# A change to a kernel

A Trainium2 kernel in raw Bass. Each change is traced through the code before it is run; then its result is given, and at the end why.

## The inputs

From the reference program:

~~~python
D_MODEL = 2048
BATCH = 1
SEQ = 256
DEPTH = 1
D_MIX = D_MODEL
D_DIFF = D_MIX // 2
D_HGRN = D_MIX - D_DIFF
DIFF_HEAD_DIM = 128
DIFF_QK_DIM = DIFF_HEAD_DIM // 2
N_DIFF_HEADS = D_DIFF // DIFF_HEAD_DIM
HGRN_HEAD_DIM = 128
N_HGRN_HEADS = D_HGRN // HGRN_HEAD_DIM
HGRN_CHUNK = 64
Q_BLOCK = 128
NUM_BUCKETS = 32
MAX_DISTANCE = 128
N_EXPERTS = 16
N_GROUPS = 4
EXPERTS_PER_GROUP = N_EXPERTS // N_GROUPS
TOP_K = 2
D_EXPERT = D_MODEL // 4
N_MOD = 6
EPS = 1e-6
IN_COLS = 3 * D_DIFF + 4 * D_HGRN
SPLITS = [D_DIFF, 2 * D_DIFF, 3 * D_DIFF, 3 * D_DIFF + D_HGRN, 3 * D_DIFF + 2 * D_HGRN, 3 * D_DIFF + 3 * D_HGRN]
kernel_name = "hybrid_diffattn_hgrn2_groupedmoe_adaln"
_drawn_inputs = setup_inputs
def setup_inputs(seed: int = 0) -> dict:
    key = jax.random.key(seed)
    ks = jax.random.split(key, 24)
    f32 = jnp.float32
    nrm = lambda k, shape, s: jax.random.normal(k, shape, f32) * s
    return {
        "x": nrm(ks[0], (BATCH, SEQ, D_MODEL), 1.0),
        "c": nrm(ks[1], (BATCH, D_MODEL), 1.0),
        "w_in": nrm(ks[2], (DEPTH, D_MODEL, IN_COLS), D_MODEL ** -0.5),
        "w_out": nrm(ks[3], (DEPTH, D_MIX, D_MODEL), D_MIX ** -0.5),
        "attn_norm": 1.0 + nrm(ks[4], (DEPTH, D_MODEL), 0.02),
        "ffn_norm": 1.0 + nrm(ks[5], (DEPTH, D_MODEL), 0.02),
        "w_ada": nrm(ks[6], (DEPTH, D_MODEL, N_MOD * D_MODEL), 0.2 * D_MODEL ** -0.5),
        "b_ada": nrm(ks[7], (DEPTH, N_MOD * D_MODEL), 0.02),
        "lambda_q1": nrm(ks[8], (DEPTH, DIFF_QK_DIM), 0.1),
        "lambda_k1": nrm(ks[9], (DEPTH, DIFF_QK_DIM), 0.1),
        "lambda_q2": nrm(ks[10], (DEPTH, DIFF_QK_DIM), 0.1),
        "lambda_k2": nrm(ks[11], (DEPTH, DIFF_QK_DIM), 0.1),
        "diff_subln": 1.0 + nrm(ks[12], (DEPTH, DIFF_HEAD_DIM), 0.02),
        "hgrn_lb": 1.0 + nrm(ks[13], (DEPTH, D_HGRN), 0.1),
        "hgrn_norm": 1.0 + nrm(ks[14], (DEPTH, HGRN_HEAD_DIM), 0.02),
        "rel_bias": nrm(ks[15], (NUM_BUCKETS, 2 * N_DIFF_HEADS), 0.5),
        "w_router": nrm(ks[16], (D_MODEL, N_EXPERTS), D_MODEL ** -0.5),
        "b_router": nrm(ks[17], (N_EXPERTS,), 0.01),
        "w_gate": nrm(ks[18], (DEPTH, N_EXPERTS, D_MODEL, D_EXPERT), D_MODEL ** -0.5),
        "w_up": nrm(ks[19], (DEPTH, N_EXPERTS, D_MODEL, D_EXPERT), D_MODEL ** -0.5),
        "w_down": nrm(ks[20], (DEPTH, N_EXPERTS, D_EXPERT, D_MODEL), D_EXPERT ** -0.5),
        "final_norm": 1.0 + nrm(ks[21], (D_MODEL,), 0.02),
    }
def setup_inputs(seed=0):
    import zlib
    import numpy as np
    out = dict(_drawn_inputs(seed))
    spreads = {}
    factors = {'attn_norm': 8.0,
     'ffn_norm': 4.635,
     'lambda_q1': 5.792,
     'lambda_k1': 8.0,
     'lambda_q2': 8.0,
     'lambda_k2': 3.996,
     'diff_subln': 8.0,
     'hgrn_norm': 8.0,
     'b_router': 8.0,
     'final_norm': 2.761}
    for name, (base, spread) in spreads.items():
        noise = np.random.default_rng([zlib.crc32(name.encode()), seed]).standard_normal(out[name].shape)
        drawn = base * np.exp(spread * noise) if base else spread * noise
        out[name] = __import__('jax').numpy.asarray(drawn.astype(out[name].dtype))
    for name, factor in factors.items():
        out[name] = (out[name] * factor).astype(out[name].dtype)
    return out
~~~

## The kernel

This version passes the check below. Parts that the changes do not touch are left out, as marked.

~~~python
import math
from contextlib import ExitStack
import numpy as np
# ... lines 4 to 9 stand in the diff
ACT = mybir.ActivationFunctionType
AX = mybir.AxisListType.X
P = 128
D = 2048
SEQ = 256
NT = SEQ // P
KT = D // P
PANEL = 512
NP_D = D // PANEL
# ... lines 19 to 21 left out
NH = D_DIFF // HD
GH = PANEL // HD
NG = NH // GH
# ... lines 25 to 28 left out
NE = 16
NGRP = 4
EPG = NE // NGRP
# ... lines 32 to 34 left out
NPAIR = NE // 2
# ... lines 36 to 48 left out
def shape_constants():
    n = np.arange(P)
    ident = np.eye(P, dtype=np.float32)
    before = (n[:, None] < n[None, :]).astype(np.float32)
    slot = np.broadcast_to(np.tile(np.arange(CAP), 2)[None, :], (P, P)).astype(np.float32)
    rank = np.broadcast_to(np.concatenate([NE - np.arange(NE), NGRP - np.arange(NGRP)])[None, :], (P, NE + NGRP))
    consts = np.concatenate([ident, before, slot, rank.astype(np.float32)], axis=1)
    masks = []
    for half in LEVELS:
# ... lines 58 to 75 left out
        self.eng, self.sem, self.n, self.turns = eng, sem, 0, 0
# ... lines 77 to 85 left out
        self.before, self.per, self.outer = self.n, per, self.turns
# ... lines 87 to 91 left out
def build_program(nc, x, c, w_in, w_out, attn_norm, ffn_norm, w_ada, b_ada, lambda_q1, lambda_k1, lambda_q2,
                  lambda_k2, diff_subln, hgrn_lb, hgrn_norm, rel_bias, w_router, b_router, w_gate, w_up, w_down,
                  final_norm, consts, masks, onehot, out):
    with ExitStack() as ctx:
        def sb(name, shape, dt=F32):
            return ctx.enter_context(nc.sbuf_tensor(name, shape, dt))
# ... lines 98 to 109 stand in the diff
        mean_w = sb("mean_w", [P, P])
        ccol = sb("ccol", [P, KT])
        cact = sb("cact", [P, KT, 32])
        resets = sb("resets", [P, SEQ])
        rows = sb("rows", [N_ROWS, P])
        brows = sb("brows", [64, P])
        cols = sb("cols", [P, N_ROWS])
        bcols = sb("bcols", [P, 64])
        mod = sb("mod", [P, 64])
        a_mul = sb("a_mul", [P, 2 * KT])
        lb = sb("lb", [P, 5, NH])
        lam = sb("lam", [1, 4, QK])
        lams = sb("lams", [1, 8])
        stat = sb("stat", [P, 64])
        count_i = sb("count_i", [1, 2], I32)
        relb = sb("relb", [BUCKETS + 1, 2 * NH])
# ... lines 126 to 131 stand in the diff
        rank16 = cst[:, 3 * P:3 * P + NE]
        rank4 = cst[:, 3 * P + NE:3 * P + NE + NGRP]
        head = ring[:, 4:6, :].rearrange("p a (b n) -> p (a b) n", n=GH * SEQ)
        def hbuf(n):
# ... lines 136 to 139 left out
        slotv = lambda s: ring[:, s, :] if s < 6 else mixT[:, :, :].rearrange("p k t -> p (k t)")
        panelv = lambda s: ring[:, s, :].rearrange("p (k n) -> p k n", n=PANEL)
        dbuf = [work[:, 0:1024], work[:, 1024:2048]]
        zbuf = [work[:, 2048:3072], work[:, 3072:4096]]
        sc_diag = work[:, 4096:5120]
        sc_off = work[:, 5120:5632]
        ohb = work[:, 5632:6656]
        sbuf = work[:, 0:1536].rearrange("p (b s n) -> p b s n", b=2, s=2)
        bias = work[:, 1536:3072].rearrange("p (b s n) -> p b s n", b=2, s=2)
        aT = work[:, 3072:4608].rearrange("p (h n) -> p h n", h=GH)
        odb = work[:, 4608:5632]
        amix = work[:, 5632:6016]
# ... lines 152 to 158 stand in the diff
        xe = work[:, 0:2048].rearrange("p (k s) -> p k s", k=KT)
        ys = work[:, 2048:4096]
        sel = work[:, 4096:4352].rearrange("p (m s) -> p m s", m=NT)
        selg = work[:, 4352:4608].rearrange("p (m s) -> p m s", m=NT)
        selT = work[:, 4608:4864]
# ... lines 164 to 170 stand in the diff
            return rt[:, n:n + w]
        logit = rview(0, 32).rearrange("p (m e) -> p m e", m=NT)
        prob = rview(64, 32).rearrange("p (m e) -> p m e", m=NT)
        pair1 = rview(96, 48).rearrange("p (g q) -> p g q", q=6)
        gsc = rview(144, 8)
        gtmp = rview(152, 8)
        msk4 = rview(160, 8)
        masked = rview(192, 32).rearrange("p (m e) -> p m e", m=NT)
        top1 = rview(224, 32).rearrange("p (m e) -> p m e", m=NT)
# ... lines 180 to 192 stand in the diff
        s_const, mask_ready = sem("constants_set"), sem("masks_ready")
        full = [sem(f"slot{s}_full") for s in range(4)]
        ada_full = [sem(f"slot{s}_full_of_ada") for s in range(2)]
        free = {s: sem(f"slot{s}_free") for s in (0, 2)}
        efull = [sem(f"expert_slot{s}_full") for s in range(7)]
        efree = [sem(f"expert_slot{s}_free") for s in range(7)]
        wr_zeroed = sem("router_padding_set")
        ada_a, ada_b = sem("ada_panel_a_done"), sem("ada_panel_b_done")
# ... lines 201 to 208 left out
        sumsq, var_ready, rstd_ready = sem("sumsq_ready"), sem("variance_ready"), sem("rstd_ready")
# ... lines 210 to 214 left out
        win_done, win_read = sem("w_in_bank_done"), sem("w_in_bank_copied")
# ... lines 216 to 222 left out
        hgrn_out = sem("hgrn_group_out")
        bias_loaded = [sem(f"bias{b}_loaded") for b in range(2)]
        max_ready, p_ready, a_ready = sem("score_max_ready"), sem("probs_ready"), sem("mixed_probs_ready")
        diff_out = sem("diff_group_out")
        wout_done, wout_read = sem("w_out_bank_done"), sem("w_out_bank_read")
        res_ready = sem("residual_chunk_ready")
        wr_loaded = sem("router_loaded")
        rt_pe, rt_act, rt_dve = sem("router_pe"), sem("router_act"), sem("router_dve")
# ... lines 231 to 244 left out
        block = ctx.enter_context(nc.Block())
        ADA0 = 4
        WIN_G, WIN_A = 3 * GH + NT, 2 * GH + NT
        WIN_ALL = NG * (WIN_G + WIN_A)
        AUX_G = 8
        AUX_A = AUX_G + 6 * NG
        AUX_O = AUX_A + 9 * NG
        HX_G = [11, 10]
        HX_A = 6
        hx_base = [NG * n for n in HX_G]
        def w_rows(w, row, col):
            return w[row:row + 8 * P, bass.ds(col, PANEL)].rearrange("(k p) n -> p k n", p=P)
# ... lines 257 to 262 stand in the diff
                sp.sem_inc(signal, GIVEN)
            for m in range(NT):
                sp.dma_start(res[:, m, :], x[m * P:(m + 1) * P, :]).then_inc(s_x, 16)
            small = lambda dst, src: sp.dma_start(dst, src).then_inc(s_small, 16)
            for n, v in enumerate((lambda_q1, lambda_q2, lambda_k1, lambda_k2)):
                small(lam[0:1, n, :], v)
            small(relb[0:BUCKETS, :], rel_bias)
            small(work[0:BUCKETS + 1, 6656 - BIAS_W:6656], onehot)
            small(work[:, 0:len(LEVELS) * P], masks)
            small(stat[:, 8:8 + NE], b_router.rearrange("(o e) -> o e", o=1).to_broadcast([P, NE]))
            def load(w, s, half, col, row=None):
                sp.dma_start(panelv(s), w_rows(w, (half if row is None else row) * 8 * P, col)).then_inc(full[s], 16)
            with sp.Fori(0, ADA0) as i:
                for pair, done in ((0, ada_a), (1, ada_b)):
                    col = (2 * i + pair) * PANEL
                    sp.wait_ge(free[2 * pair], GIVEN + i)
                    load(w_ada, 2 * pair, 0, col)
                    sp.wait_ge(done, GIVEN + i)
                    load(w_ada, 2 * pair + 1, 1, col)
            with sp.Fori(0, NG) as i:
                for t, (wcol, nbanks) in enumerate(((COL_FH, 0), (COL_QH, GH), (COL_IH, 2 * GH), (COL_GH, 2 * GH + NT))):
                    n = 4 * i + t
                    sp.wait_ge(free[2], GIVEN + ADA0 + n)
                    load(w_in, 2, 0, wcol + i * PANEL)
                    if t == 0:
                        sp.wait_ge(ada_b, GIVEN + ADA0)
                    sp.wait_ge(win_done, GIVEN + WIN_G * i + nbanks)
                    load(w_in, 3, 1, wcol + i * PANEL)
            for n, col in enumerate((2 * D, 5 * D)):
                sp.dma_start(gates_bc[:, n * D:(n + 1) * D], b_ada[0:1, col:col + D].to_broadcast([P, D])).then_inc(s_bload, 16)
            with sp.Fori(0, NG) as j:
                for t, (wcol, nbanks) in enumerate(((COL_QD, 0), (COL_KD, GH), (COL_VD, 2 * GH))):
                    n = ADA0 + 4 * NG + 3 * j + t
                    sp.wait_ge(free[2], GIVEN + n)
                    load(w_in, 2, 0, wcol + j * PANEL)
# ... lines 298 to 318 stand in the diff
                    return w[bass.ds(e + a, 1), rows, :].rearrange("o p n -> (o p) n")
                kin = lambda w, q, a: pick(w, a, slice(q * 4 * P, (q + 1) * 4 * P)).rearrange("(k p) n -> p k n", p=P)
                dst = lambda s, a: slotv(s).rearrange("p (e k n) -> p e k n", e=2, k=4)[:, a]
                kdn = lambda q, a: pick(w_down, a, slice(q * P, (q + 1) * P))
                dsd = lambda s, a: slotv(s).rearrange("p (e n) -> p e n", e=2)[:, a]
                plan = [(w_gate, 0, 0, efree[0], n), (w_gate, 1, 1, up_done, n), (w_gate, 2, 2, efree[2], 2 * n),
                        (w_gate, 3, 3, efree[3], n), (w_up, 0, 4, efree[4], 2 * n), (w_up, 1, 5, y_done, NP_D * n),
# ... lines 326 to 333 stand in the diff
                    else:
                        sp.wait_ge(released, value)
                    for a in range(2):
                        if w is None:
# ... lines 338 to 344 stand in the diff
            sp.wait_ge(routed, 1)
            most = sp.value_load(count_i[0:1, 0:1], min_val=0, max_val=SEQ)
            with sp.If(most > CAP):
                with sp.Fori(1, ROUNDS) as r:
                    with sp.Fori(0, NPAIR) as i:
                        expert_loads(r * NPAIR + i, 2 * i, False)
            for m in range(NT):
                for a, at in enumerate((slice(0, D // 2), slice(D // 2, D))):
                    sp.wait_ge(out_ready, 2 * m + a + 1)
                    sp.dma_start(out[m * P:(m + 1) * P, at], res[:, m, at]).then_inc(out_saved, 16)
            sp.wait_ge(out_saved, 16 * 2 * NT)
        @block.gpsimd
        def _(pool):
# ... lines 358 to 363 left out
            pool.dma_start(bias_rows.ap(), work[0:2 * NH, 6656:6656 + BIAS_W]).then_inc(brow_saved, 16)
            def load_ada(n, col):
                for s, used in ((0, free[0]), (1, ada_a)):
                    pool.wait_ge(used, GIVEN + n)
                    pool.dma_start(panelv(s), w_rows(w_ada, s * 8 * P, col)).then_inc(ada_full[s], 16)
            pool.wait_ge(full[2], 16 * (ADA0 + 1))
            with pool.Fori(0, NG) as i:
                ch.enter(i, 1)
                for t in range(3):
                    load_ada(ADA0 + 4 * i + t, 3 * D + (4 * i + t) * PANEL)
                pool.wait_ge(b_ready, i + 1)
                for lv, n in enumerate(LEVELS[1:] + [P]):
# ... lines 376 to 378 left out
                    if n < P:
# ... lines 380 to 382 left out
                        if n < CHUNK:
                            pool.tensor_tensor(d4[:, :, 0, :], ref, b4[:, :, 0, :], ALU.subtract)
                            pool.tensor_tensor(d4[:, :, 1, :], b4[:, :, 1, :], ref, ALU.subtract).then_inc(d_ready, 1)
                        else:
                            pool.tensor_tensor(d4[:, :, 0, :], ref, b4[:, :, 0, :], ALU.subtract).then_inc(d_ready, 1)
# ... lines 388 to 403 left out
            with pool.Fori(0, NG) as j:
                for h in range(GH):
                    if h < 3:
                        load_ada(ADA0 + 4 * NG + 3 * j + h, (8 + 3 * j) * PANEL if h == 0 else (8 + h + 11 * j) * PANEL)
                    if h == 0:
                        pool.wait_ge(hgrn_out, GIVEN + NG)
# ... lines 410 to 417 left out
        def _(pe):
            def mm(o, lhsT, rhs, start=True, stop=True):
                return pe.matmul(o, lhsT, rhs, start=start, stop=stop)
# ... lines 421 to 424 left out
            mm(hx[1][0:2 * NH, 0:BIAS_W], relb[:, :], work[0:BUCKETS + 1, 6656 - BIAS_W:6656]).then_inc(pre_t, 1)
            pe.wait_ge(lam_ready, 1)
            mm(hx[0][:, 0:1], ones[0:1, :], lams[0:1, 4:5]).then_inc(pre_t, 1)
# ... lines 428 to 439 left out
            def ada(n, s, filled, done):
                pe.wait_ge(ada_copied, GIVEN + n)
                for half in range(2):
                    pe.wait_ge(full[s + half], filled)
# ... lines 444 to 447 left out
                    ins.then_inc(done if half else free[s], 1)
# ... lines 449 to 453 left out
            def ada_spread(row, use):
                pe.wait_ge(aux_read, GIVEN + use)
                mm(aux[:, :], ones[:, :], arow[row]).then_inc(aux_full, 1)
            def project_T(filled, banks, hooks, first=False):
                for half in range(2):
                    pe.wait_ge(full[2 + half], filled)
                    wp = panelv(2 + half)
                    order = [(k, b) for k in range(8) for b in range(GH)] if half == 0 else \
# ... lines 462 to 464 left out
                    for at, (k, b) in enumerate(order):
# ... lines 466 to 471 left out
                        if half and k == 7:
                            ins.then_inc(win_done, 1)
                        elif half == 0 and at == len(order) - 1:
                            ins.then_inc(free[2], 1)
# ... lines 476 to 479 left out
            def project(filled, banks, hooks):
                for half in range(2):
                    pe.wait_ge(full[2 + half], filled)
                    wp = panelv(2 + half)
                    order = [(k, m) for k in range(8) for m in range(NT)] if half == 0 else \
                            [(k, m) for m in range(NT) for k in range(8)]
                    for at, (k, m) in enumerate(order):
# ... lines 487 to 490 left out
                        if half and k == 7:
                            ins.then_inc(win_done, 1)
                        elif half == 0 and at == len(order) - 1:
                            ins.then_inc(free[2], 1)
# ... lines 495 to 533 left out
            with pe.Fori(0, NG) as i:
# ... lines 535 to 538 left out
                def turn_ada(t, use):
                    pe.wait_ge(ada_a, GIVEN + ADA0 + 4 * i + t + 1)
                    ada_columns(t % 2, use)
                def outputs(h):
# ... lines 543 to 550 left out
                    mm(o[:, P:SEQ], vv[:, 1, :], sc_diag[:, h * SEQ + P:(h + 1) * SEQ], start=False).then_inc(hx_full[b], 1)
# ... lines 552 to 556 left out
                for t in range(4):
                    filled = 16 * (ADA0 + 4 * i + t + 1)
                    if t == 2:
                        project(filled, panels[t], beside[t])
                    else:
                        project_T(filled, panels[t], beside[t], t == 0)
                norm_sums([HX_G[b] * i + 9 - b for b in range(2)], u0 + 3, zbuf[0])
                turn_ada(3, u0 + 5)
            def scores(j, h):
                for s in range(2):
                    pe.wait_ge(hx_read[s], GIVEN + hx_base[s] + HX_A * j + h)
                for s in range(2):
                    r = slice(s * QK, (s + 1) * QK)
                    q, k = heads(qd)[r, h, :], heads(kd)[r, h, :]
                    mm(hx[s][:, 0:SEQ], q[:, P:SEQ], k)
                    mm(hx[s][:, SEQ:SEQ + P], q[:, 0:P], k[:, 0:P]).then_inc(hx_full[s], 1)
# ... lines 573 to 578 left out
            with pe.Fori(0, NG) as j:
                w0 = WIN_G * NG + WIN_A * j
                a0 = AUX_A + 9 * j
                panels = [[w0] * 4, [w0 + b + 1 for b in range(4)], [w0 + GH + b + 1 for b in range(NT)]]
                def turn_ada(t, use):
                    pe.wait_ge(ada_a, GIVEN + ADA0 + 4 * NG + 3 * j + t + 1)
                    ada_spread(t % 2, use)
                for t in range(3):
                    filled = 16 * (ADA0 + 4 * NG + 3 * j + t + 1)
                    if t == 0:
                        project_T(filled, panels[t], [])
                    elif t == 1:
                        project_T(filled, panels[t], [nop, lambda: turn_ada(0, a0), nop, nop, nop, lambda: turn_ada(1, a0 + 1)])
                    else:
                        pe.wait_ge(win_read, GIVEN + w0 + 2 * GH)
                        scores(j, 0)
                        project(filled, panels[t], [
# ... lines 596 to 599 left out
                for h in range(GH):
                    b = h % 2
                    pe.wait_ge(aux_read, GIVEN + a0 + 4 + h)
                    pe.wait_ge(hx_read[b], GIVEN + hx_base[b] + HX_A * j + 4 + h // 2)
                    vv = toks(vd)[:, :, h * HD:(h + 1) * HD]
                    o = hx[b]
                    mm(o[:, 0:P], vv[:, 0, :], aT[:, h, 0:P])
# ... lines 607 to 639 stand in the diff
            for q in range(KT // 2):
                for k in range(2):
                    for m in range(NT):
                        ins = pe.transpose(bank[q][:, k * SEQ + m * P:k * SEQ + (m + 1) * P],
# ... lines 644 to 646 left out
            for k in range(KT):
                q = k // 2
                pe.wait_ge((xt_a, xt_v)[q % 2], 4 + q // 2 + 1)
                ins = mm(bank[0][32 * (k % 4):32 * (k % 4) + 32, 0:SEQ], wr[:, k, :], h2T[:, k, :], start=k < 4, stop=k >= KT - 4)
            ins.then_inc(rt_pe, 1)
# ... lines 652 to 654 left out
            ins.then_inc(rt_pe, 1)
            pe.wait_ge(chosen_ready, 1)
            mm(bank[2][:, 0:NE], before, chosen[:, 0, :])
            mm(bank[2][:, NE:2 * NE], ones[:, :], chosen[:, 0, :], stop=False)
            mm(bank[2][:, NE:2 * NE], before, chosen[:, 1, :], start=False)
            mm(bank[2][:, 2 * NE:3 * NE], ones[:, :], chosen[:, 0, :], stop=False)
            mm(bank[2][:, 2 * NE:3 * NE], ones[:, :], chosen[:, 1, :], start=False).then_inc(rt_pe, 1)
            def experts(n, r):
                half = [slice(0, CAP), slice(CAP, P)]
                pe.wait_ge(sel_ready, n + r + 1)
                def gather(j):
                    b = j % 2
                    pe.wait_ge(m_read[b], GIVEN + 3 * n + j // 2)
                    for kk in range(4):
                        k = 4 * j + kk
                        for m in range(NT):
                            ins = mm(hx[b][:, kk * P:(kk + 1) * P], xn2[:, m, k * P:(k + 1) * P], sel[:, m, :],
# ... lines 672 to 678 left out
                def expert_part(o, q, s, filled, done):
                    pe.wait_ge(efull[s], filled)
                    wp = slotv(s).rearrange("p (e k n) -> p e k n", e=2, k=4)
                    for kk in range(4):
                        k = 4 * q + kk
                        for e in range(2):
                            ins = mm(o[half[e], :], xe[:, k, half[e]], wp[:, e, kk, :], start=k == 0, stop=k == KT - 1)
                    ins.then_inc(done if q == 3 else efree[s], 1)
# ... lines 687 to 705 left out
                for f, s in enumerate((2, 3, 4, 5)):
                    pe.wait_ge(efull[s], 32 * (2 * n + 2))
                    wp = ring[:, s, :].rearrange("p (e n) -> p e n", e=2)
# ... lines 709 to 717 left out
                pe.wait_ge(y_gated, NP_D * n + NP_D)
                for m in range(NT):
                    for dc in range(NP_D):
                        if m:
                            pe.wait_ge(sc_read, GIVEN + 8 * n + dc + 1)
                        mm(pw[dc][:, :], selT[:, m * P:(m + 1) * P], ys[:, dc * PANEL:(dc + 1) * PANEL]).then_inc(sc_done, 1)
# ... lines 724 to 732 left out
        def _(act):
# ... lines 734 to 745 left out
            for m in range(NT):
                act.activation(xn[:, m, :], res[:, m, :], ACT.Square, accum_out=stat[:, m:m + 1]).then_inc(sumsq, 1)
            act.wait_ge(pre_t, 1)
            act.activation(cols[:, :], aux[:, 0:N_ROWS], ACT.Copy).then_inc(pre_v, 1)
# ... lines 750 to 752 left out
            act.activation(bcols[:, :], acc[:, 0:64], ACT.Copy).then_inc(pre_v, 1)
            act.wait_ge(pre_t, 3)
            act.activation(work[0:2 * NH, 6656:6656 + BIAS_W], hx[1][0:2 * NH, 0:BIAS_W], ACT.Copy).then_inc(brow_ready, 1)
# ... lines 756 to 760 left out
            act.activation(stat[:, 4:5], hx[0][:, 0:1], ACT.Copy, scale=-1.0).then_inc(pre_v, 1)
            for q in range(0, KT // 2, 2):
                act.wait_ge(xt_full, q + 1)
                act.activation(hT[:, 2 * q:2 * q + 2, :].rearrange("p k t -> p (k t)"), pw[q % 4][:, :], ACT.Copy).then_inc(xt_a, 1)
            def copy_row(done, value):
                act.wait_ge(done, GIVEN + value)
                act.activation(arow[0], acc[:, :], ACT.Copy).then_inc(ada_copied, 1)
# ... lines 768 to 777 left out
            def copy_banks(w0, dst):
                for b in range(GH):
                    act.wait_ge(win_done, GIVEN + w0 + b + 1)
                    act.activation(dst[:, b * SEQ:(b + 1) * SEQ], pw[b][:, 0:SEQ], ACT.Copy).then_inc(win_read, 1)
            def copy_queries(w0, dst):
                for b in range(GH):
                    act.wait_ge(win_done, GIVEN + w0 + b + 1)
                    act.activation(dst[:, b * SEQ:(b + 1) * SEQ].rearrange("p (c n) -> p c n", n=P),
                                   backwards(pw[b][:, 0:SEQ]), ACT.Copy, scale=float(QK) ** -0.5).then_inc(win_read, 1)
            def copy_values(w0, dst):
                for m in range(NT):
                    act.wait_ge(win_done, GIVEN + w0 + m + 1)
                    act.activation(toks(dst)[:, m, :], pw[m][:, :], ACT.Copy).then_inc(win_read, 1)
            def head_outputs(used, dst, square):
                for h in range(GH):
                    b = h % 2
                    act.wait_ge(hx_full[b], used[b] + h // 2 + 1)
                    at = slice(h * SEQ, (h + 1) * SEQ)
                    act.activation(dst[:, at], hx[b][:, 0:SEQ], ACT.Copy)
                    act.activation(square[:, at], hx[b][:, 0:SEQ], ACT.Square).then_inc(hx_read[b], 1)
            def rstd(read, n, src, dst):
                act.wait_ge(aux_read, GIVEN + read)
# ... lines 800 to 802 left out
            with act.Fori(0, NG) as i:
                w0 = WIN_G * i
                act.wait_ge(hgrn_out, GIVEN + i)
# ... lines 806 to 812 left out
                for lv, n in enumerate(LEVELS[1:] + [P]):
# ... lines 814 to 817 left out
                    elif n == CHUNK:
# ... lines 819 to 826 left out
                    if lv == 4:
                        copy_values(w0 + 2 * GH, vh)
                head_outputs([HX_G[b] * i + 9 - b for b in range(2)], ohb, zbuf[0])
                copy_banks(w0 + 2 * GH + NT, gh)
# ... lines 831 to 837 stand in the diff
                act.wait_ge(diff_out, GIVEN + j)
                copy_queries(w0, qd)
                copy_banks(w0 + GH, kd)
                def probs_forward(h):
                    act.wait_ge(aux_full, a0 + 4 + h)
                    act.activation(aT[:, h, :].rearrange("p (c n) -> p c n", n=P), backwards(aux[:, 0:3 * P]),
                                   ACT.Copy).then_inc(aux_read, 1)
                for h in range(GH):
                    act.wait_ge(max_ready, GH * j + h + 1)
                    for s in range(2):
                        for q, (at, n) in enumerate(((0, SEQ), (SEQ, P))):
# ... lines 849 to 855 left out
                copy_values(w0 + 2 * GH, vd)
                act.wait_ge(a_ready, GH * j + GH)
                head_outputs([hx_base[b] + HX_A * j + 4 for b in range(2)], odb, osq_d)
                rstd(a0 + 9, NG + j, rs_d, rs_d)
# ... lines 860 to 870 stand in the diff
                act.wait_ge(xt_full, KT // 2 + q + 1)
                for k in (2 * q, 2 * q + 1):
                    ins = act.activation(h2T[:, k, :], bank[q][:, (k % 2) * SEQ:(k % 2 + 1) * SEQ], ACT.Identity,
                                         scale=a_mul[:, KT + k:KT + k + 1], bias=mod[:, 2 * KT + k:2 * KT + k + 1])
                ins.then_inc(xt_a, 1)
            act.wait_ge(wout_read, NT * NP_D)
            act.dma_start(fnorm, final_norm.rearrange("(o d) -> o d", o=1).to_broadcast([P, D])).then_inc(fn_loaded, 16)
            act.wait_ge(rt_pe, 1)
            act.activation(lt, bank[0][:, 0:SEQ], ACT.Copy).then_inc(rt_act, 1)
            act.wait_ge(rt_dve, 1)
            act.activation(prob, prob, ACT.Exp).then_inc(rt_act, 1)
            def experts(n):
                for j in (0, 2):
                    act.wait_ge(m_full[0], 3 * n + j // 2 + 1)
                    for kk in range(4):
                        k = 4 * j + kk
                        ins = act.activation(xe[:, k, :], hx[0][:, kk * P:(kk + 1) * P], ACT.Identity,
# ... lines 888 to 890 left out
                act.activation(selT, hx[0][:, 0:SEQ], ACT.Copy).then_inc(m_read[0], 1)
# ... lines 892 to 894 left out
                act.activation(hidT[:, :, :], hx[1][:, :].rearrange("p (f s) -> p f s", f=FT), ACT.Copy).then_inc(m_read[1], 1)
# ... lines 896 to 904 left out
            for m in range(NT):
                act.activation(xn2[:, m, :], res[:, m, :], ACT.Square, accum_out=stat[:, m:m + 1]).then_inc(sumsq, 1)
        @block.vector
        def _(dve):
# ... lines 909 to 914 left out
            dve.memset(pos[:, :, :], -1.0)
            dve.memset(gate[:, :, :], 0.0)
# ... lines 917 to 920 left out
            dve.wait_ge(sumsq, NT)
            ts(stat[:, 2:4], stat[:, 0:2], 1.0 / D, EPS, ALU.mult, ALU.add).then_inc(var_ready, 1)
            dve.wait_ge(s_small, 16 * 17)
            dve.tensor_copy(msk[:, :, :].rearrange("p l n -> p (l n)"), work[:, 0:len(LEVELS) * P]).then_inc(mask_ready, 1)
# ... lines 925 to 927 left out
            for m in range(NT):
                ts(xn[:, m, :], res[:, m, :], stat[:, 2 + m:3 + m], None, ALU.mult).then_inc(xn_ready, 1)
            dve.wait_ge(pre_v, 1)
            lbc = cols[:, ROW_LB:ROW_LB + NH]
            tt(lb[:, 0, :], lbc, lbc, ALU.subtract).then_inc(pre_d, 1)
# ... lines 933 to 938 left out
            stt(lams[0:1, 4:5], lams[0:1, 2:3], LAMBDA_INIT, lams[0:1, 3:4], ALU.add, ALU.subtract).then_inc(lam_ready, 1)
# ... lines 940 to 946 left out
            for q in range(1, KT // 2, 2):
                dve.wait_ge(xt_full, q + 1)
                dve.tensor_copy(hT[:, 2 * q:2 * q + 2, :].rearrange("p k t -> p (k t)"), pw[q % 4][:, :]).then_inc(xt_v, 1)
            def sum_columns(use, col):
                dve.wait_ge(aux_full, use + 1)
                part = aux[:, :].rearrange("p (q n) -> p q n", q=4)
                dve.reduce_sum(mod[:, bass.ds(col, 4)], part, axis=AX).then_inc(aux_read, 1)
            def sum_panel(n, row, posted, parts=range(4)):
                for part in parts:
                    half = part // 2
                    if part == 0:
                        dve.wait_ge(aux_full, posted)
                    if part % 2 == 0:
                        dve.wait_ge(ada_full[half], 16 * (n - ADA0 + 1))
                    for k in range(part % 2 * 4, part % 2 * 4 + 4):
                        kk = 8 * half + k
                        if kk == 0:
                            ins = ts(arow[row], panelv(half)[:, k, :], ccol[:, kk:kk + 1], None, ALU.mult)
                        else:
                            ins = stt(arow[row], panelv(half)[:, k, :], ccol[:, kk:kk + 1], arow[row], ALU.mult, ALU.add)
                        if k < 7:
                            ch.link(ins)
                        elif half == 0:
                            ins.then_inc(free[0], 1)
                            dve.wait_ge(free[0], GIVEN + n + 1)
                        else:
                            ins.then_inc(ada_a, 1)
# ... lines 974 to 988 left out
            with dve.Fori(0, NG) as i:
# ... lines 990 to 1034 left out
                for level in range(1, 8):
# ... lines 1036 to 1038 left out
                    if level < 5:
                        sum_panel(n0 + 2, 0, u0 + 1, [level - 1])
# ... lines 1041 to 1043 left out
                sum_panel(n0 + 3, 1, u0 + 2)
                for q in range(2):
                    dve.wait_ge(aux_full, u0 + 4 + q)
                    ts(dbuf[0][:, q * PANEL:(q + 1) * PANEL], aux[:, :], EPS, None, ALU.add).then_inc(aux_read, 1)
# ... lines 1048 to 1057 left out
                ch.link(tt(ohb, ohb, dbuf[1], ALU.mult))
                tt(mixT[:, bass.ds(NH + GH * i, GH), :].rearrange("p h t -> p (h t)"), ohb, gh, ALU.mult).then_inc(hgrn_out, 1)
                ch.leave(NG)
            dve.wait_ge(s_bload, 32)
            def add_gate(use, col):
# ... lines 1063 to 1068 stand in the diff
                n0 = ADA0 + 4 * NG + 3 * j
                sum_panel(n0, 0, a0)
                sum_panel(n0 + 1, 1, a0)
                add_gate(a0, 3 * j * PANEL)
                sum_panel(n0 + 2, 0, a0 + 1)
                add_gate(a0 + 1, (3 * j + 1) * PANEL)
# ... lines 1075 to 1087 left out
                def mixed(h):
# ... lines 1089 to 1094 left out
                    for q, (at, n) in enumerate(((0, SEQ), (SEQ, P))):
                        ch.step(ts(amix[:, at:at + n], sbuf[:, b, 1, at:at + n], hstat[:, b, 5 + 2 * q:6 + 2 * q], None, ALU.mult))
                    ch.wait()
                    for q, (at, n) in enumerate(((0, SEQ), (SEQ, P))):
# ... lines 1099 to 1102 left out
                add_gate(a0 + 2, (3 * j + 2) * PANEL)
# ... lines 1104 to 1107 left out
                for q in range(2):
                    dve.wait_ge(aux_full, a0 + 8 + q)
                    ts(rs_d[:, q * PANEL:(q + 1) * PANEL], aux[:, :], EPS, None, ALU.add).then_inc(aux_read, 1)
                dve.wait_ge(or_ready, NG + j + 1)
                for b in range(2):
                    dve.wait_ge(hx_read[b], GIVEN + hx_base[b] + HX_A * (j + 1))
# ... lines 1114 to 1125 stand in the diff
                if q:
                    dve.wait_ge(res_ready, q)
# ... lines 1128 to 1135 stand in the diff
            dve.wait_ge(rstd_ready, 2)
            dve.wait_ge(res_ready, NT * NP_D)
            ts(xn2[:, 0, :], res[:, 0, :], stat[:, 2:3], None, ALU.mult).then_inc(xn_ready, 1)
            for q in range(1, KT // 2, 2):
# ... lines 1140 to 1148 left out
            dve.wait_ge(rt_pe, 2)
            br = stat[:, 8:8 + NE].rearrange("p (o e) -> p o e", o=1).to_broadcast([P, NT, NE])
            parts = bank[1][:, 0:NT * P].rearrange("p (m q n) -> p m n q", m=NT, q=4)[:, :, 0:NE, :]
# ... lines 1152 to 1154 left out
            tt(prob, logit, spread(m2, NE), ALU.subtract).then_inc(rt_dve, 1)
# ... lines 1156 to 1158 left out
            ch.link(tt(prob, prob, spread(rs, NE), ALU.mult))
# ... lines 1160 to 1175 left out
            r16 = rank16.rearrange("p (o e) -> p o e", o=1).to_broadcast([P, NT, NE])
            for best, value in ((top1, v1), (top2, v2)):
                ch.link(dve.reduce_max(value, masked, axis=AX))
                ch.link(tt(t16, masked, spread(value, NE), ALU.is_equal))
# ... lines 1180 to 1193 left out
            dve.wait_ge(rt_pe, 3)
# ... lines 1195 to 1206 left out
            def experts(n, e, ch):
# ... lines 1208 to 1224 left out
                for dc in range(NP_D):
                    dve.wait_ge(y_done, NP_D * n + dc + 1)
# ... lines 1227 to 1229 left out
                for q in range(NT * NP_D):
# ... lines 1231 to 1233 left out
                    tt(res[:, m, at], pw[dc][:, :], res[:, m, at], ALU.add).then_inc(sc_read, 1)
# ... lines 1235 to 1257 left out
            dve.wait_ge(sumsq, 2 * NT + NT * NP_D)
# ... lines 1259 to 1261 left out
            for m in range(NT):
                for at in (slice(0, D // 2), slice(D // 2, D)):
                    stt(res[:, m, at], res[:, m, at], stat[:, 2 + m:3 + m], fnorm[:, at], ALU.mult, ALU.mult).then_inc(out_ready, 1)
# ... lines 1265 to 1284 left out
~~~

## The check

Each version is built for the chip and then run in the instruction-level simulator with its race detector on. The run must end, and the outputs must be finite and agree with the reference within bounds. A version can fail by a data race, a semaphore race, a deadlock, NaN or inf, wrong values, a read of memory that it has not written, or a refusal by the build. The simulator fills memory that was never written with NaN and refuses most reads of bytes that still belong to an earlier tile.

## Change 1, to the kernel above

~~~diff
--- before.py
+++ after.py
@@ -4,6 +4,7 @@
 import concourse.bass as bass
 from concourse import mybir
 F32 = mybir.dt.float32
+F32R = mybir.dt.float32r
 I32 = mybir.dt.int32
 U8 = mybir.dt.uint8
 ALU = mybir.AluOpType
@@ -98,12 +99,9 @@
         def sem(name):
             return ctx.enter_context(nc.semaphore(name))
         SLOT = 8 * PANEL
-        ring = sb("ring", [P, 6, SLOT])
         res = sb("res", [P, NT, D])
-        hT = sb("hT", [P, KT, SEQ])
         mixT = sb("mixT", [P, KT, SEQ])
         gates_bc = sb("gates_bc", [P, 2 * D])
-        work = sb("work", [P, 7168])
         cst = sb("cst", [P, 3 * P + NE + NGRP])
         msk = sb("msk", [P, len(LEVELS), P], U8)
         ones = sb("ones", [P, P])
@@ -126,6 +124,19 @@
         nhalf = sb("nhalf", [P, 1])
         hstat = sb("hstat", [P, 2, 8])
         waiter = sb("waiter", [1, 2 * len(LEVELS)])
+        pos = sb("pos", [P, NT, NE + 2])
+        gate = sb("gate", [P, NT, NE + 2])
+        arow0 = sb("arow0", [P, PANEL])
+        with ExitStack() as shared:
+            ring = shared.enter_context(nc.sbuf_tensor("ring", [P, 6, SLOT], F32))
+            hT = shared.enter_context(nc.sbuf_tensor("hT", [P, KT, SEQ], F32))
+            work = shared.enter_context(nc.sbuf_tensor("work", [P, 7168], F32))
+        sb("ring_slots_0_to_3", [P, 4, SLOT])
+        w_part0 = sb("w_parts_even", [P, 2, 4, PANEL], F32R)
+        mix_hgrn = sb("mix_parts_hgrn", [P, 2, KT // 2, SEQ], F32R)
+        mix_diff = sb("mix_parts_attention", [P, 2, KT // 2, SEQ], F32R)
+        w_part1 = sb("w_parts_odd", [P, 2, 4, PANEL], F32R)
+        w_part = [w_part0, w_part1]
         ident = cst[:, 0:P]
         before = cst[:, P:2 * P]
         slot_id = cst[:, 2 * P:3 * P]
@@ -152,7 +163,8 @@
         osq_d = work[:, 0:1024]
         rs_d = work[:, 5632:6656]
         tmp = work[:, 4608:5120]
-        arow = [sb("arow", [P, PANEL])[:, :], work[:, 6656:7168]]
+        squares = [work[:, 4096:4608], work[:, 5632:6144], work[:, 6144:6656]]
+        arow = [arow0[:, :], work[:, 6656:7168]]
         xn = mixT[:, :, :].rearrange("p k t -> p (k t)").rearrange("p (m n) -> p m n", m=NT)
         xn2 = hT[:, :, :].rearrange("p k t -> p (k t)").rearrange("p (m n) -> p m n", m=NT)
         h2T = mixT
@@ -164,7 +176,7 @@
         hid = work[:, 4864:5376]
         hidT = work[:, 5376:5888].rearrange("p (f s) -> p f s", f=FT)
         fnorm = gates_bc[:, 0:D]
-        wr = work[:, 0:KT * 32].rearrange("p (k e) -> p k e", k=KT)
+        wr = work[:, 5120:5120 + KT * 32].rearrange("p (k e) -> p k e", k=KT)
         lt = work[:, KT * 32:KT * 32 + SEQ]
         rt = work[:, 1024:1536]
         def rview(n, w):
@@ -180,13 +192,13 @@
         top2 = rview(256, 32).rearrange("p (m e) -> p m e", m=NT)
         t16 = rview(288, 32).rearrange("p (m e) -> p m e", m=NT)
         chosen = rview(320, 32).rearrange("p (m e) -> p m e", m=NT)
-        pos = sb("pos", [P, NT, NE + 2])
-        gate = sb("gate", [P, NT, NE + 2])
         bias_rows = nc.dram_tensor("bias_rows", (2 * NH, BIAS_W), F32, kind="Internal")
         bank = [ctx.enter_context(nc.psum_tensor(f"bank{b}", [P, PANEL], F32)) for b in range(8)]
         pw = bank[0:4]
         acc, aux = bank[4], bank[5]
         hx = bank[6:8]
+        mix_high, mix_low = sem("mix_high_parts"), sem("mix_low_parts")
+        w_high, w_low, w_used = sem("w_out_high_parts"), sem("w_out_low_parts"), sem("w_out_parts_used")
         s_x = sem("x_loaded")
         s_small = sem("vectors_loaded")
         s_bload = sem("gate_bias_loaded")
@@ -257,6 +269,13 @@
         GIVEN = 1
         given = [free[0], free[2], ada_a, ada_b, win_done, win_read, ada_copied, aux_read, hgrn_out, diff_out,
                  hid_ready, sc_read] + hx_read + m_read
+        def w_slot(n, q):
+            return (0 if n == 2 else 2) + q // 2
+        def w_filled(n, q):
+            return 16 * (ADA0 + 1) if n == 2 else 16 * (ADA0 + 7 * NG + (n + 1 if n < 2 else 3))
+        def w_released(at):
+            n, q = (at + 2) // 4, (at + 2) % 4
+            return NT * (n + 1) if q == 3 else 3 * n + q - 1
         @block.sync
         def _(sp):
             for signal in given:
@@ -298,21 +317,21 @@
                     sp.wait_ge(win_done, GIVEN + WIN_G * NG + WIN_A * j + nbanks)
                     load(w_in, 3, 1, wcol + j * PANEL)
             n = ADA0 + 4 * NG + 3 * NG
-            for t in range(2):
-                sp.wait_ge(free[2], GIVEN + n + t)
-                load(w_out, 2, 1, t * PANEL)
-                if t == 0:
-                    sp.wait_ge(win_done, GIVEN + WIN_ALL)
-                else:
-                    sp.wait_ge(wout_done, NT)
-                load(w_out, 3, 0, t * PANEL)
+            sp.wait_ge(free[2], GIVEN + n)
+            load(w_out, 2, 1, 0)
+            sp.wait_ge(win_done, GIVEN + WIN_ALL)
+            load(w_out, 3, 0, 0)
+            sp.wait_ge(free[2], GIVEN + n + 1)
+            load(w_out, 2, 1, PANEL)
+            sp.wait_ge(w_low, 2)
+            load(w_out, 3, 0, PANEL)
             sp.wait_ge(free[0], GIVEN + n + 2)
             load(w_out, 0, 1, 2 * PANEL)
             sp.wait_ge(ada_a, GIVEN + n + 2)
             load(w_out, 1, 0, 2 * PANEL)
-            sp.wait_ge(free[2], GIVEN + n + 2)
+            sp.wait_ge(w_low, 4)
             load(w_out, 2, 1, 3 * PANEL)
-            sp.wait_ge(wout_done, 2 * NT)
+            sp.wait_ge(w_low, 6)
             load(w_out, 3, 0, 3 * PANEL)
             def expert_loads(n, e, first):
                 def pick(w, a, rows):
@@ -326,8 +345,8 @@
                         (w_up, 2, 6, efree[6], n), (w_up, 3, 1, efree[1], n + 1),
                         (None, 0, 2, efree[2], 2 * n + 1), (None, 1, 3, gate_done, n + 1),
                         (None, 2, 4, efree[4], 2 * n + 1), (None, 3, 5, efree[5], n + 1)]
-                before_first = [(free[0], GIVEN + n_slot0), (wout_done, 3 * NT), (free[2], GIVEN + n_slot0),
-                                (wout_done, 4 * NT), (sumsq, NT + NT * NP_D), (diff_out, GIVEN + NG), (rt_pe, 1)]
+                before_first = [(w_low, 8), (w_low, 10), (w_low, 12), (w_low, 14), (wout_done, 4 * NT),
+                                (wout_done, 4 * NT), (rt_pe, 1)]
                 for k, (w, q, s, released, value) in enumerate(plan):
                     if first and k < len(before_first):
                         sp.wait_ge(*before_first[k])
@@ -338,7 +357,6 @@
                             sp.dma_start(dsd(s, a), kdn(q, a)).then_inc(efull[s], 16)
                         else:
                             sp.dma_start(dst(s, a), kin(w, q, a)).then_inc(efull[s], 16)
-            n_slot0 = ADA0 + 7 * NG + 3
             expert_loads(0, 0, True)
             with sp.Fori(1, NPAIR) as i:
                 expert_loads(i, 2 * i, False)
@@ -607,33 +625,42 @@
                     mm(o[:, P:SEQ], vv[:, 0, :], aT[:, h, P:2 * P], stop=False)
                     mm(o[:, P:SEQ], vv[:, 1, :], aT[:, h, 2 * P:3 * P], start=False).then_inc(hx_full[b], 1)
                 norm_sums([hx_base[b] + HX_A * j + 4 for b in range(2)], a0 + 7, osq_d)
-            def out_project(n, s, filled, read):
+            def out_first_half():
                 pe.wait_ge(win_read, GIVEN + WIN_ALL)
-                pe.wait_ge(wout_read, read)
-                for half in range(2):
-                    pe.wait_ge(full[s + half], filled)
-                    if half:
-                        pe.wait_ge(diff_out, GIVEN + NG)
-                    else:
-                        pe.wait_ge(hgrn_out, GIVEN + NG)
-                    wp = panelv(s + half)
-                    order = [(k, m) for k in range(8) for m in range(NT)] if half == 0 else \
-                            [(k, m) for m in range(NT) for k in range(8)]
-                    for at, (k, m) in enumerate(order):
-                        kk = k if half else 8 + k
-                        ins = mm(pw[2 * (n % 2) + m][:, :], mixT[:, kk, m * P:(m + 1) * P], wp[:, k, :],
-                                 start=half == 0 and k == 0, stop=half == 1 and k == 7)
-                        if half and k == 7:
-                            ins.then_inc(wout_done, 1)
-                        elif half == 0 and at == len(order) - 1:
-                            ins.then_inc(free[s], 1)
+                pe.wait_ge(full[2], 16 * (used + 1))
+                pe.wait_ge(hgrn_out, GIVEN + NG)
+                for k in range(8):
+                    for m in range(NT):
+                        ins = mm(pw[m][:, :], mixT[:, 8 + k, m * P:(m + 1) * P], panelv(2)[:, k, :], start=k == 0, stop=False)
+                ins.then_inc(free[2], 1)
+            def out_quarter(n, q):
+                at = 4 * n + q - 2
+                w = w_part[at % 2]
+                mix = mix_diff if q >= 2 else mix_hgrn
+                pe.wait_ge(mix_low, 2 if q >= 2 else 1)
+                if q == 0:
+                    pe.wait_ge(wout_read, 2 * n - 2) if n > 1 else None
+                pe.wait_ge(w_high, at + 1)
+                pe.wait_ge(w_low, at + 1)
+                order = [(k, m) for m in range(NT) for k in range(4)] if q == 3 else [(k, m) for k in range(4) for m in range(NT)]
+                for k, m in order:
+                    kk = 4 * (q % 2) + k
+                    for part, (a, b) in enumerate(((0, 0), (0, 1), (1, 0))):
+                        ins = mm(pw[2 * (n % 2) + m][:, :], mix[:, a, kk, m * P:(m + 1) * P], w[:, b, k, :],
+                                 start=q == 0 and k == 0 and part == 0, stop=q == 3 and k == 3 and part == 2)
+                    if q == 3 and k == 3:
+                        ins.then_inc(wout_done, 1)
+                if q < 3:
+                    ins.then_inc(w_used, 1)
             used = ADA0 + 7 * NG
-            for t in range(2):
-                out_project(t, 2, 16 * (used + t + 1), 0)
-                pe.wait_ge(ada_a, GIVEN + used + t + 1)
-                ada_spread(t, AUX_O + t)
-            out_project(2, 0, 16 * (ADA0 + 1), 2)
-            out_project(3, 2, 16 * (used + 3), 4)
+            for n in range(NP_D):
+                if n == 0:
+                    out_first_half()
+                for q in range(2 if n == 0 else 0, 4):
+                    out_quarter(n, q)
+                if n < 2:
+                    pe.wait_ge(ada_a, GIVEN + used + n + 1)
+                    ada_spread(n, AUX_O + n)
             pe.wait_ge(xn_ready, 2 * NT)
             pe.wait_ge(aux_read, GIVEN + AUX_O + 2)
             pe.wait_ge(wout_read, 8)
@@ -831,7 +858,10 @@
                 act.wait_ge(g_clamped, i + 1)
                 act.activation(zbuf[1], zbuf[1], ACT.Exp, scale=-1.0).then_inc(g_exp, 1)
                 rstd(AUX_G + 6 * i + 5, i, dbuf[0], dbuf[1])
+            def split_high(high, source, done):
+                act.activation(high, source, ACT.Copy).then_inc(done, 1)
             act.wait_ge(hgrn_out, GIVEN + NG)
+            split_high(mix_hgrn[:, 0, :, :], mixT[:, KT // 2:KT, :], mix_high)
             with act.Fori(0, NG) as j:
                 w0 = WIN_G * NG + WIN_A * j
                 a0 = AUX_A + 9 * j
@@ -860,11 +890,25 @@
             act.wait_ge(diff_out, GIVEN + NG)
             act.wait_ge(wr_zeroed, 1)
             act.dma_start(wr[:, :, 0:NE], w_router.rearrange("(k p) e -> p k e", p=P)).then_inc(wr_loaded, 16)
-            for q in range(NT * NP_D):
+            def square_chunk(q):
                 n, m = q // NT, q % NT
                 act.wait_ge(res_ready, q + 1)
-                act.activation(ring[:, 4, q * PANEL:(q + 1) * PANEL], res[:, m, n * PANEL:(n + 1) * PANEL], ACT.Square,
+                if q >= len(squares):
+                    act.wait_ge(sumsq, NT + q + 1 - len(squares))
+                act.activation(squares[q % len(squares)], res[:, m, n * PANEL:(n + 1) * PANEL], ACT.Square,
                                accum_out=stat[:, 52 + m * NP_D + n:53 + m * NP_D + n]).then_inc(sumsq, 1)
+            split_high(mix_diff[:, 0, :, :], mixT[:, 0:KT // 2, :], mix_high)
+            for at in range(4 * NP_D - 2):
+                n, q = (at + 2) // 4, (at + 2) % 4
+                act.wait_ge(full[w_slot(n, q)], w_filled(n, q))
+                if at >= 2:
+                    act.wait_ge(wout_done if at % 4 == 3 else w_used, w_released(at - 2))
+                split_high(w_part[at % 2][:, 0, :, :], panelv(w_slot(n, q))[:, 4 * (q % 2):4 * (q % 2) + 4, :], w_high)
+                if n and q == 2:
+                    for m in range(NT):
+                        square_chunk(NT * (n - 1) + m)
+            for m in range(NT):
+                square_chunk(NT * (NP_D - 1) + m)
             act.wait_ge(rstd_ready, 2)
             act.activation(xn2[:, 1, :], res[:, 1, :], ACT.Copy, scale=stat[:, 3:4]).then_inc(xn_ready, 1)
             for q in range(0, KT // 2, 2):
@@ -1063,6 +1107,10 @@
                 dve.wait_ge(aux_full, use + 1)
                 g = gates_bc[:, bass.ds(col, PANEL)]
                 tt(g, aux[:, :], g, ALU.add).then_inc(aux_read, 1)
+            def split_low(low, source, high, done):
+                tt(low, source, high.bitcast(F32), ALU.subtract).then_inc(done, 1)
+            dve.wait_ge(mix_high, 1)
+            split_low(mix_hgrn[:, 1, :, :], mixT[:, KT // 2:KT, :], mix_hgrn[:, 0, :, :], mix_low)
             with dve.Fori(0, NG) as j:
                 ch.enter(j, PER_DIFF)
                 a0 = AUX_A + 9 * j
@@ -1114,12 +1162,11 @@
                 stt(mixT[:, bass.ds(GH * j, GH), :].rearrange("p h t -> p (h t)"), odb, cols[:, ROW_SUB:ROW_SUB + 1],
                     rs_d, ALU.mult, ALU.mult).then_inc(diff_out, 1)
                 ch.leave(NG)
-            dve.memset(work[:, 0:KT * 32], 0.0).then_inc(wr_zeroed, 1)
+            dve.wait_ge(diff_out, GIVEN + NG)
+            dve.memset(work[:, 5120:5120 + KT * 32], 0.0).then_inc(wr_zeroed, 1)
             ch.link(tt(mod[:, 2 * KT:4 * KT], mod[:, 2 * KT:4 * KT], bcols[:, 2 * KT:4 * KT], ALU.add))
             ch.link(stt(a_mul[:, KT:2 * KT], mod[:, 3 * KT:4 * KT], 1.0, cols[:, ROW_FN:ROW_FN + KT], ALU.add, ALU.mult))
-            for t in range(2):
-                sum_panel(ADA0 + 7 * NG + t, t, AUX_O)
-            for q in range(NT * NP_D):
+            def out_chunk(q):
                 n, m = q // NT, q % NT
                 at = slice(n * PANEL, (n + 1) * PANEL)
                 dve.wait_ge(wout_done, q + 1)
@@ -1128,8 +1175,28 @@
                 tt(tmp, pw[2 * (n % 2) + m][:, :], gates_bc[:, at], ALU.mult).then_inc(wout_read, 1)
                 dve.wait_ge(wout_read, q + 1)
                 tt(res[:, m, at], res[:, m, at], tmp, ALU.add).then_inc(res_ready, 1)
-                if q in (1, 3):
-                    add_gate(AUX_O + q // 2, (6 + q // 2) * PANEL)
+            for at in range(4 * NP_D - 2):
+                n, q = (at + 2) // 4, (at + 2) % 4
+                if at == 0:
+                    dve.wait_ge(mix_high, 2)
+                    split_low(mix_diff[:, 1, :, :], mixT[:, 0:KT // 2, :], mix_diff[:, 0, :, :], mix_low)
+                dve.wait_ge(w_high, at + 1)
+                if at >= 2:
+                    dve.wait_ge(wout_done if at % 4 == 3 else w_used, w_released(at - 2))
+                split_low(w_part[at % 2][:, 1, :, :], panelv(w_slot(n, q))[:, 4 * (q % 2):4 * (q % 2) + 4, :],
+                          w_part[at % 2][:, 0, :, :], w_low)
+                if at < 8:
+                    if at < 2:
+                        sum_panel(ADA0 + 7 * NG, 0, AUX_O, [2 * at, 2 * at + 1])
+                    elif at < 6:
+                        sum_panel(ADA0 + 7 * NG + 1, 1, AUX_O, [at - 2])
+                if n and q == 1:
+                    for m in range(NT):
+                        out_chunk(NT * (n - 1) + m)
+                    if n <= 2:
+                        add_gate(AUX_O + n - 1, (5 + n) * PANEL)
+            for m in range(NT):
+                out_chunk(NT * (NP_D - 1) + m)
             dve.wait_ge(sumsq, NT + NT * NP_D)
             ch.link(dve.reduce_sum(stat[:, 0:2], stat[:, 52:60].rearrange("p (m n) -> p m n", m=NT), axis=AX))
             ts(stat[:, 2:4], stat[:, 0:2], 1.0 / D, EPS, ALU.mult, ALU.add).then_inc(var_ready, 1)
~~~

### Trace

**Step 1, the hunks.**
- F32R is defined.
- `ring`, `hT` and `work` move into `shared`, which closes; five tensors are then allocated: four ring slots, `w_part0`, `mix_hgrn`, `mix_diff`, `w_part1`. `pos`, `gate` and `arow0` move ahead of them.
- `squares` is three pieces of `work`; `wr` moves to `work[5120:5632]`.
- Five semaphores are added, with the helpers `w_slot`, `w_filled` and `w_released`.
- SP: w_out loads and first expert loads wait on `w_low` or `wout_done`.
- PE: n=0's first half stays fp32; the other fourteen quarters use three float32r products.
- ACT writes high parts and DVE low parts; ada sums, residual chunks and squares are interleaved between them.

**Step 2, addresses.** Per partition, `ring` is 98304 bytes, `hT` 16384 and `work` 28672, 143360 together. Afterwards 65536 + 4×16384 = 131072 are taken, so the peak does not grow. With stack allocation `w_part0` lies on slot 4, `mix_hgrn` on slot 5, `mix_diff` on `hT`, and `w_part1` on `work[0:4096]`. The tail `work[4096:7168]` belongs to no live tensor. Would a later `sb` land there? The three known later ones were moved ahead, and none is printed after `w_part1`.

**Step 3, does the early split destroy live data?** ACT does `act.wait_ge(hgrn_out, GIVEN + NG)` and writes slot 5 before the attention loop. Slot 5 is entries 4 to 7 of `head`. The last HGRN reader, `tt(mixT..., ohb, gh, ...)`, posts `hgrn_out`. Whether `qd`, `kd`, `vd` lie in entries 0 to 3 is in the omitted lines 136 to 139. This remains the one open overlap.

For the other three, ACT passes `diff_out >= GIVEN + NG` first. By then the V projection has read `hT`, PE has read `aT`, the head tensors and `osq_d`, and DVE has finished with `rs_d`. The printed chain `win_done`, `win_read`, `hx_full`, `aux_read`, `diff_out` orders those reads before the writes.

**Step 4, same-engine reads on DVE.** The Trainium skill's VectorE page warns that its pipeline drain does not make a read after write safe. `split_low` for `mix_hgrn` reads `mixT` written by DVE. It waits on `mix_high >= 1`, raised by ACT only after all `hgrn_out` increments. The `mix_diff` split waits on `mix_high >= 2`, behind `diff_out`. The `wr` memset crosses `odb`; its added `dve.wait_ge(diff_out, GIVEN + NG)` orders it behind the final `stt`.

**Step 5, slots and fills.** at=0 is (n,q)=(0,2), at=1 is (0,3), at=2 is (1,0), at=6 is (2,0), at=13 is (3,3). Slots 2 and 3 were filled used=ADA0+7NG times, so n=0 and n=1 need used+1 and used+2 fills, and n=3 needs used+3. Slot 0's `full` is at ADA0 and needs ADA0+1 for n=2; Pool posts `ada_full` instead. `w_filled` gives exactly these. q<2 pairs `mixT[8+kk]` with row half 1, and q>=2 pairs `mixT[kk]` with half 0, as loaded.

**Step 6, releasing the parts.** `w_used` reaches 1 at at=0, then 2, 3, 4 at at=2, 3, 4, then 5 at at=6. `w_released` gives 1 for (0,2), 2 for (1,0), 4 for (1,2), 5 for (2,0). For at=3 the waited quarter is at=1, q=3, through `wout_done >= 2`, selected by `at % 4 == 3`. At at=13 the quarter is at=11, value 9, which is correct. The last matmul carries the increment, and the TensorE page says matmuls complete in program order.

**Step 7, reloading slots.** Slot 3 for n=1 waits for `w_low >= 2`, after at=0 and 1 read it. Slots 2 and 3 for n=3 wait for 4 and 6. The first expert loads wait for 8, 10, 12 and 14: at 6–7, 8–9, 10–11, 12–13. DVE raises `w_low` after `w_high`, so ACT's read is covered too. Slots 4 and 5 wait for `wout_done >= 8`, the last use of `w_part0` and `mix_hgrn`. Slot 6 waits for `rt_pe >= 1`.

**Step 8, can the engines wait in a circle?** DVE finishes ada panel 0 at at=1, so PE passes `ada_a` after n=0. DVE at=3 runs chunks 0 and 1, needing only `wout_done >= 2`, then `add_gate(AUX_O)`, needing the first spread. ACT at=4 writes its part before it waits on `res_ready`. The second ada panel takes at=2 to 5; SP's slot 0 load is released at at=3 and slot 1 at at=5. Neither panel needs n=2's weights, and slot 3's n=1 load is earlier on SP. DVE at=7 has chunks 2 and 3 and the second `add_gate`; PE at n=3 waits for `wout_read >= 4` from there. At the tail, ACT at=12 waits for chunks 4 and 5 from DVE at=11, which needs `wout_done >= 6` from at=9. There is no cycle.

**Step 9, PSUM.** n=0 opens with `start=k == 0` in fp32, and the float32r quarters continue with start False, ending at part 2 of k=3. Each bank holds one group. n=2 waits for two reads of banks 0 and 1, n=3 for four. No two engines meet in a bank.

**Step 10, scratch and operands.** `squares` covers 4096–4608 and 5632–6656, `tmp` 4608–5120, `wr` 5120–5632, `arow[1]` starts at 6656: disjoint. Square q≥3 waits for `sumsq >= NT+q-2`, square q−3's completion. `hid` and `hidT` overlap `wr`; the router matmul reads it before expert matmuls in PE order. `xn2` overwrites `mix_diff` only after `rstd_ready >= 2`, which follows all eight chunks.

Both matmul operands are F32R, written by ACT and DVE as F32R with matching `[P,4,512]` and `[P,8,256]` shapes. The subtraction reads the rounded high part as F32, so high·high + high·low + low·high drops only low·low. The Trainium skill mentions float32r matmuls but does not give their rounding.

**Step 11, weighing.** No printed line yields a certain failure. The riskiest new access is the early `mix_hgrn` write over slot 5; `hgrn_out` closes its past, while the attention tensors' places are unseen. A lesser risk is float32r precision ahead of the router. The forecast is a pass.

Verdict before the run: it passes the check (chance of passing: 79 in 100).

### Result

The version passed the check.

## Why change 1 passed

A near version failed with a data race:

~~~text
RaceCondition: Single-core race (core 0)
WRITE(work) without proper synchronization with prior op READ(work) which is DVE instruction #532, but this WRITE is only synchronized with DVE instructions through #531.
[cut]
~~~

From that version to this one:

~~~diff
--- before.py
+++ after.py
@@ -1163,4 +1163,5 @@
                     rs_d, ALU.mult, ALU.mult).then_inc(diff_out, 1)
                 ch.leave(NG)
+            dve.wait_ge(diff_out, GIVEN + NG)
             dve.memset(work[:, 5120:5120 + KT * 32], 0.0).then_inc(wr_zeroed, 1)
             ch.link(tt(mod[:, 2 * KT:4 * KT], mod[:, 2 * KT:4 * KT], bcols[:, 2 * KT:4 * KT], ALU.add))
~~~

The place where it could most easily have broken is the router padding. The change moves `wr` from `work[:, 0:KT * 32]` to `work[:, 5120:5632]`, the upper half of `odb = work[:, 4608:5632]`. DVE's final attention `stt` reads `odb` and posts `diff_out`; a few lines later DVE clears `wr` with `memset`. Program order on one engine did not satisfy the race detector.

`dve.wait_ge(diff_out, GIVEN + NG)` makes the memset wait for that instruction's own increment in the last trip. Without only this line, the near version failed: a WRITE of `work` was not ordered with a prior READ by DVE #532, being synchronized only through #531. The message names no source line; #532 is likely that last `stt`, and the memset the write.

In the kernel before the change the memset covered columns 0 to 511, which touch neither `odb` nor `rs_d`, so that kernel did not need this wait. That these two DVE instructions need a completion wait, since a later write follows a read of the same bytes, comes from the message. The VectorE page measures only read-after-write, so harm on a chip is not run.

The trace in hindsight. Step 4 decided it: it saw that "The `wr` memset crosses `odb`" and closed it with the added `diff_out` wait, exactly the line whose absence fails. Recounted: `w_released` for the quarter at 11 gives 9, and nine `w_used` increments come by then; slots 2 and 3 need used+1, used+2 and used+3 fills. Step 11 ranked the `mix_hgrn` write riskiest, while the near run points to the memset. Step 3 rested on left-out lines for the places of `qd`, `kd` and `vd`; the run settles, in the simulator, that the slot 5 write did no harm. Float32r precision held within the bounds there; its rounding on a chip stays open.

To carry over. When a scratch view is moved within a shared buffer, recompute which older views it now overlaps, and check that a wait or an explicit drain orders its first write after the completion of their last reader, even when both run on VectorE.
